# A change to a kernel

A Trainium2 kernel in raw Bass. Each change is traced through the code before it is run; then its result is given, and at the end why.

## The inputs

From the reference program:

~~~python
D_MODEL = 1024
BATCH = 1
SEQ = 2048
DEPTH = 2
CTX_LEN = 256
GRID_W = 64
N_MIXERS = 2
HGRN_HEADS = 8
HGRN_HEAD_DIM = D_MODEL // HGRN_HEADS
HGRN_WIDTH = HGRN_HEADS * HGRN_HEAD_DIM
CHUNK = 64
POOL_WINDOWS = (2, 4, 8, 16)
POOL_WIDTH = D_MODEL
POOL_GROUPS = len(POOL_WINDOWS)
POOL_GROUP_DIM = POOL_WIDTH // POOL_GROUPS
N_HGRN_LAYERS = (DEPTH + 1) // 2
N_POOL_LAYERS = DEPTH // 2
EPS = 1e-6
kernel_name = 'hybrid_hgrn2_pool_prefix_dit'
_drawn_inputs = setup_inputs
def setup_inputs(seed: int = 0) -> dict:
    key = jax.random.key(seed)
    ks = jax.random.split(key, 18)
    d, e, g = D_MODEL, HGRN_WIDTH, POOL_GROUP_DIM
    n = jax.random.normal
    return {
        'x': n(ks[0], (BATCH, SEQ, d), jnp.float32),
        'c': n(ks[1], (BATCH, d), jnp.float32),
        'ctx': n(ks[2], (BATCH, CTX_LEN, d), jnp.float32),
        'c_ctx': n(ks[3], (d,), jnp.float32),
        'ada_w': n(ks[4], (DEPTH, d, 3 * d), jnp.float32) * (0.5 * d ** -0.5),
        'ada_b': n(ks[5], (DEPTH, 3 * d), jnp.float32) * 0.02,
        'norm_w': 1.0 + 0.05 * n(ks[6], (DEPTH, d), jnp.float32),
        'hgrn_w_in': n(ks[7], (N_HGRN_LAYERS, d, 5 * e), jnp.float32) * d ** -0.5,
        'hgrn_lb_logits': 0.1 * n(ks[8], (N_HGRN_LAYERS, 2, e), jnp.float32),
        'hgrn_gnorm_w': 1.0 + 0.05 * n(ks[9], (N_HGRN_LAYERS, e), jnp.float32),
        'hgrn_w_out': n(ks[10], (N_HGRN_LAYERS, e, d), jnp.float32) * e ** -0.5,
        'pool_w_in': n(ks[11], (N_POOL_LAYERS, d, 2 * POOL_WIDTH), jnp.float32) * d ** -0.5,
        'pool_w_grp': n(ks[12], (N_POOL_LAYERS, POOL_GROUPS, g, g), jnp.float32) * g ** -0.5,
        'pool_scale': 1.0 + 0.05 * n(ks[13], (N_POOL_LAYERS, POOL_WIDTH), jnp.float32),
        'pool_w_out': n(ks[14], (N_POOL_LAYERS, POOL_WIDTH, d), jnp.float32) * POOL_WIDTH ** -0.5,
        'final_norm_w': 1.0 + 0.05 * n(ks[15], (d,), jnp.float32),
    }
def setup_inputs(seed=0):
    import zlib
    import numpy as np
    out = dict(_drawn_inputs(seed))
    spreads = {}
    factors = {'ctx': 8.0,
     'c_ctx': 8.0,
     'norm_w': 3.191,
     'hgrn_lb_logits': 8.0,
     'hgrn_gnorm_w': 5.732,
     'pool_scale': 6.186}
    for name, (base, spread) in spreads.items():
        noise = np.random.default_rng([zlib.crc32(name.encode()), seed]).standard_normal(out[name].shape)
        drawn = base * np.exp(spread * noise) if base else spread * noise
        out[name] = __import__('jax').numpy.asarray(drawn.astype(out[name].dtype))
    for name, factor in factors.items():
        out[name] = (out[name] * factor).astype(out[name].dtype)
    return out
~~~

## The kernel

This version passes the check below. Parts that the changes do not touch are left out, as marked.

~~~python
import concourse.bass as bass
from concourse import mybir
from contextlib import ExitStack
FP32 = mybir.dt.float32
FP32R = mybir.dt.float32r
BF16 = mybir.dt.bfloat16
U8 = mybir.dt.uint8
ALU = mybir.AluOpType
ACT = mybir.ActivationFunctionType
P = 128
D = 1024
KT = D // P
SEQ = 2048
CTX = 256
NCOL = CTX + SEQ
BLK = 512
NBLK = SEQ // BLK
HEADS = 8
CHUNK = 64
GRID_W = 64
WINDOWS = (2, 4, 8, 16)
EPS = 1e-6
CLAMP = 2.0 ** 60
R_ADAB, R_NORM, R_GN, R_LB, R_PS, R_C, R_CC, R_ALL = 0, 48, 64, 72, 88, 96, 104, 112
GROUPS = ([("v", "c")] + [("v", b) for b in range(NBLK)] + [("q", b) for b in range(NBLK)]
# ... lines 26 to 28 left out
NG = len(GROUPS)
SLICES = ["v", "q", "f", "b", "z"]
W_COL = {"f": 0, "b": 1, "v": 2, "q": 3, "z": 4}
NS = len(SLICES)
NHALF = 2 * NS
F0 = 9
X0 = 5
NV = 5
NX = NG - X0
NF = 10
NA = 8
LAST_OF = {k: max(i for i, g in enumerate(GROUPS) if g[0] == k) for k in SLICES}
assert NG == 23 and NX == 18
NLATE = 16
LCOL = 4 * D // NLATE
def late_pieces(st, first, top):
    if first:
        n = 4 if st == 9 else 3
        seen = range(3 * (st - 5), 3 * (st - 5) + n) if 5 <= st <= 9 else range(0)
        return seen[:1] if top else seen[1:]
    i = 2 * (st - 1) - (1 if top else 0)
    return range(i, i + 1) if 0 <= i < NLATE else range(0)
def late_sum_at(st, first):
    return {9: 0, 10: 1}.get(st) if first else {7: 0, 10: 1}.get(st)
LATE_ADD = 16
LATE_OUT = 19
def width(blk):
    return CTX if blk == "c" else BLK
def first_col(blk):
    return 0 if blk == "c" else CTX + blk * BLK
def chain_steps(fi):
    return sum(4 if i in (0, 5) else 8 for i in range(fi + 1))
NCHAIN = chain_steps(NF - 1)
AHEAD = 14
def lat(fi):
    return None if fi in (0, 5) else (fi - 1 if fi < 5 else fi - 2)
CUTS = {0: [(0, 2), (0, 3)], 5: [(0, 4), (0, 5)], 9: [(0, 6), (0, 7)],
        14: [(0, 8), (0, 9)], 19: [(1, 0), (1, 1)]}
RING = 4
def hybrid_kernel(nc, x, ctx, ada_w, ada_late, vecs, w_in, w_out, pool_w_in, pool_w_grp, pool_w_out,
                  final_w, ident_in, mask_in, inv_in, out):
    x1_d = nc.dram_tensor("x1_scratch", (SEQ, D), FP32, kind="Internal").ap()
    gt_d = nc.dram_tensor("gated_scratch", (D, SEQ), FP32, kind="Internal").ap()
    gy_d = nc.dram_tensor("pooled_scratch", (D, SEQ), FP32, kind="Internal").ap()
    gate_d = nc.dram_tensor("gate_scratch", (32, P), FP32, kind="Internal").ap()
    es = ExitStack()
    with es:
# ... lines 76 to 78 left out
        def place(name, shape, dt):
# ... lines 80 to 89 left out
            assert cursor[0] <= top, (name, cursor[0], top)
            return t
        def sem(name):
            return es.enter_context(nc.semaphore(name))
        bank = [es.enter_context(nc.psum_tensor(f"bank{i}", [P, BLK], FP32)) for i in range(8)]
        PJ0, PJ1, TB, AB, U0, U1, OB, MB = range(8)
        MROW = (U0, OB, MB, PJ1)
# ... lines 97 to 108 left out
        late = place("late", [P, 4 * KT], FP32)
        reset = place("reset", [P, BLK], BF16)
        one_col = place("one_col", [P, 1], FP32)
        held = cursor[0]
# ... lines 113 to 124 left out
        em = place("em", [P, 8], FP32)
# ... lines 126 to 132 left out
        q_t = place("q_t", [P, NBLK, BLK], FP32)
        o_t = place("o_t", [P, NBLK, BLK], FP32)
        xa = place("xa", [P, 2, BLK], FP32)
        xb = place("xb", [P, 2, BLK], FP32)
        qp = place("qp", [P, 2, BLK], FP32)
# ... lines 138 to 197 left out
        def og_tile(which, layer, i):
            if layer == 0 and i == 0:
                return og_first[which]
            return {"raw": og, "hi": og_hi, "lo": og_lo, "bf": og_bf}[which][:, i % 2, :, :]
# ... lines 202 to 212 left out
        def wo_raw(layer, k):
            if layer == 0:
                return wo_raw0[:, k, :]
            return wo_raw1a[:, k, :] if k < 4 else wo_raw1b[:, k - 4, :]
        def slot0(n):
            return hf1_at + (n + 1) * 2 * D * 4
        cursor[0] = w_at
        py = place("py", [P, 2, 2, NBLK, BLK], FP32)
# ... lines 221 to 238 left out
        def pw(which, m):
            a, b = {"hi": (pw_hi_a, pw_hi_b), "lo": (pw_lo_a, pw_lo_b), "bf": (pw_bf_a, pw_bf_b)}[which]
            return a[:, m, :, :] if m < 2 else b[:, m - 2, :, :]
# ... lines 242 to 256 left out
        def need(e, name, per, h, c):
            v = h * per + c
            if not isinstance(v, int) or v > 0:
                e.wait_ge(s[name], v)
        def heads(e, body):
            for h in range(HEADS):
                body(h, h == 0, h == HEADS - 1)
        NT0 = NCOL // P
        NTL = SEQ // P
        GT0 = [(0, 2)] + [(2 + 4 * b, 4) for b in range(NBLK)]
        def load_x0(sp, t):
            if t >= 8:
                g = next(i for i, (a, n) in enumerate(GT0) if a <= t - 8 < a + n)
                sp.wait_ge(s["tr_done"], KT * (g + 1))
            src = ctx[t * P:(t + 1) * P, :] if t < 2 else x[(t - 2) * P:(t - 1) * P, :]
            sp.dma_start(xt0[:, t % 8, :], src).then_inc(s[f"x_in{t % 8}"], 16)
        def out_bank(layer, i):
            return PJ0 if (i + layer) % 2 == 0 else OB
        def tile_of(i):
            return 4 * (NBLK - 1 - i // 4) + i % 4
        def bf_ready(e, layer, i):
            if i == 0:
                e.wait_ge(s["obf0_ready"], layer + 1)
            else:
                e.wait_ge(s["obf_ready"], (NTL - 1) * layer + i)
# ... lines 282 to 296 left out
        def store_gy(sp, g):
            for n in range(2 * NBLK):
# ... lines 299 to 304 left out
                if g == 3 and n == 2 * NBLK - 1:
                    sp.wait_ge(s["proj_done"], HEADS * NG + 64)
                    sp.dma_start(gateb[:, :], gate_d[3 * KT:4 * KT, :].rearrange("(a k) n -> a (k n)", a=1)
                                 .to_broadcast([P, D])).then_inc(s["gate_in"], 16)
                    sp.dma_start(fwb[:, :], final_w.to_broadcast([P, D])).then_inc(s["fw_in"], 16)
                sp.wait_ge(s["gy_ready"], 2 * NBLK * g + n + 1)
                if g == 3 and n == 2 * NBLK - 1:
# ... lines 312 to 322 left out
        def store_out(sp, i):
            sp.wait_ge(s["fin_act"], i + 1)
            t = tile_of(i)
            sp.dma_start(out[t * P:(t + 1) * P, :], xr[:, i % 3, :]).then_inc(s[f"out_done{i % 3}"], 16)
        def ppool_free(act, g, n):
            act.wait_ge(s["p_ready"], 1 + g * 8 + max(n - 1, 0))
        def gy_free(act, g, n):
            if n >= 2:
                act.wait_ge(s["gy_ready"], g * 8 + n - 1)
        rms_n = [0]
        def rms(act, src, junk, row, t):
            act.activation(junk, src, ACT.Square, accum_out=ssq[:, row, t:t + 1]).then_inc(s["nrm_act"], 1)
            rms_n[0] += 1
            act.wait_ge(s["nrm_act"], rms_n[0])
            act.activation(rstd[:, row, t:t + 1], ssq[:, row, t:t + 1], ACT.Ln, scale=1.0 / D,
                           bias=eps[:, 0:1]).then_inc(s["nrm_act"], 1)
            rms_n[0] += 1
            act.wait_ge(s["nrm_act"], rms_n[0])
            act.activation(rstd[:, row, t:t + 1], rstd[:, row, t:t + 1], ACT.Exp, scale=-0.5
                           ).then_inc(s["nrm_act"], 1)
            rms_n[0] += 1
        def token_stats(act, t):
            act.wait_ge(s[f"x_in{t % 8}"], 16 * (t // 8 + 1))
            rms(act, xt0[:, t % 8, :], junk0[:, :], 0, t)
        def modulate_first(act, g):
            w = GT0[g][1] * P
            for k in range(KT):
                n = KT * g + k
                act.wait_ge(s["tr_done"], n + 1)
                if n >= 2:
                    act.wait_ge(s["hf_ready"], n - 1)
                row = 1 if g == 0 else 0
                act.activation(hf0[:, n % 2, 0:w], bank[(AB, U1)[n % 2]][:, 0:w], ACT.Identity,
                               scale=gmul[:, row, k:k + 1], bias=gadd[:, row, k:k + 1]).then_inc(s["h_mod"], 1)
                if k % 2 and g + 1 < len(GT0):
                    token_stats(act, GT0[g + 1][0] + k // 2)
        @block.sync
        def _(sp):
# ... lines 361 to 363 left out
            def load_half(h, m):
                need(sp, "w_cut", NHALF, h, m - 1)
                sp.dma_start(w_raw[:, m % 2, :, :].rearrange("p k n -> p (k n)"),
                             w_in[bass.ds(h, 1), m, :, :].rearrange("a p n -> (a p) n")).then_inc(s[f"raw_in{m % 2}"], 16)
# ... lines 368 to 376 left out
            def load_late(h, i):
                need(sp, "late_acc", NLATE, h, i - 1)
                sp.dma_start(ada1[i % 2][:, :], ada_late[i % KT, bass.ds(h * 2 + i // KT, 1), :, :].rearrange("a p n -> (a p) n")
                             ).then_inc(s[f"late_in{i % 2}"], 16)
            def head(h, first, last):
                for st in range(NG):
                    for dh, m in CUTS.get(st, []):
# ... lines 384 to 401 left out
            load_gated(sp, 0, 0)
            sp.wait_ge(s["x_done"], NX * HEADS)
            sp.wait_ge(s["o_done"], NA * HEADS)
            sp.wait_ge(s["og_mul"], NBLK * HEADS)
# ... lines 406 to 417 left out
            def load_slices(g, ms):
                for m in ms:
                    n = 8 * g + m
                    if n >= 2:
                        sp.wait_ge(s["pw_cut"], n - 1)
                    sl, half = m // 2, m % 2
                    col = (0 if sl < 2 else D) + g * 2 * P + (sl % 2) * P
                    sp.dma_start(pw_raw[:, n % 2, :, :],
                                 pw_v[:, 4 * half:4 * half + 4, col:col + P]).then_inc(s[f"praw_in{n % 2}"], 16)
# ... lines 427 to 460 left out
        def _(pool):
# ... lines 462 to 464 left out
            def cut_half(h, m):
# ... lines 466 to 473 left out
                pool.tensor_tensor(w_hi[:, b, :, :], raw, zero_col[:, 0:1].unsqueeze(2).to_broadcast([P, 4, P]),
                                   ALU.add).then_inc(s["w_part"], 1)
                pool.tensor_copy(w_bf[:, b, :, :], raw).then_inc(s["w_part"], 1)
                need(pool, "w_part", 2 * NHALF, h, 2 * m + 1)
                pool.tensor_tensor(w_lo[:, b, :, :], raw, w_hi[:, b, :, :].bitcast(FP32),
                                   ALU.subtract).then_inc(s["w_cut"], 1)
            for m in range(2):
                cut_half(0, m)
            def head(h, first, last):
                for st in range(NG):
                    if first and st == NV:
# ... lines 485 to 504 left out
            def round_gated(layer):
                for i in range(1, NTL):
                    n = NTL * layer + i
                    pool.wait_ge(s[f"ot_in{i % 2}"], 16 * (n // 2 + 1))
                    if i >= 2:
                        pool.wait_ge(s["y_done"], n - 1)
                    if n == 1:
                        pool.wait_ge(s["og_ready"], NBLK * HEADS)
                    pool.tensor_copy(og_bf[:, i % 2, :, :], og[:, i % 2, :, :]).then_inc(s["obf_ready"], 1)
# ... lines 514 to 519 left out
            for n in range(32):
# ... lines 521 to 536 left out
                pool.tensor_tensor(pw("lo", m), raw, pw("hi", m).bitcast(FP32),
                                   ALU.subtract).then_inc(s["pw_cut"], 1)
            pool.wait_ge(s["gy_ready"], 32)
            round_gated(1)
        @block.scalar
        def _(act):
            act.preload_act_table_set("natural_log_exp_and_others")
            sa = [0]
            def step(ins):
                sa[0] += 1
                ins.then_inc(s["set_act"], 1)
                act.wait_ge(s["set_act"], sa[0])
            act.wait_ge(s["set_dve"], 1)
            step(act.activation(sil[:, 0, :], vcol[:, R_C:R_C + 16], ACT.Exp, scale=-1.0))
            for t in range(2):
                token_stats(act, t)
# ... lines 553 to 562 left out
            act.wait_ge(s["set_dve"], 2)
            step(act.activation(lbt[:, 2, :], lbt[:, 1, :], ACT.Exp))
            step(act.activation(lbt[:, 3, :], lbt[:, 0, :], ACT.Exp, scale=-1.0))
            act.wait_ge(s["set_dve"], 5)
            modulate_first(act, 0)
            def head(h, first, last):
                for st in range(NG):
                    if first and st < NBLK:
                        modulate_first(act, st + 1)
                    kind, blk = GROUPS[st]
                    w = width(blk)
                    need(act, "proj_done", NG, h, st + 1)
                    pj = bank[PJ0 + st % 2]
                    if kind == "v":
                        need(act, "v_tr", NV, h, st)
                        act.activation(v_t[:, 0:w], pj[:, 0:w], ACT.Copy).then_inc(s["proj_read"], 1)
                    else:
                        xi = st - X0
                        p = xi % 2
                        need(act, "x_done", NX, h, xi - 1)
                        ex = act.activation(xa[:, p, 0:w], pj[:, 0:w], ACT.Exp, scale=-1.0)
                        if kind in "qz":
                            act.activation(xb[:, p, 0:w], pj[:, 0:w], ACT.Copy).then_inc(s["proj_read"], 1)
                        else:
                            ex.then_inc(s["proj_read"], 1)
                    if last and st == NG - 1:
                        round_tile(0, 0)
                    fi = st - 1 - F0
                    if 0 <= fi < NF:
                        p = (fi + 4) % 2
                        fwd = fi < 5
                        n = 4 if fi in (0, 5) else 8
                        bc = xa[:, p, 0:n * CHUNK].rearrange("p (c t) -> p c t", t=CHUNK)
                        need(act, "scanned", NF, h, fi + 1)
                        mid = bc[:, :, CHUNK // 2 - 1] if fwd else bc[:, ::-1, CHUNK // 2]
                        act.activation(em[:, 0:n], mid, ACT.Exp).then_inc(s["small"], 1)
                        need(act, "centred", NF, h, fi + 1)
                        need(act, "small", NF, h, fi + 1)
                        act.activation(xa[:, p, 0:n * CHUNK], xb[:, p, 0:n * CHUNK], ACT.Exp).then_inc(s["e1_ready"], 1)
                        act.activation(kexp(p, n), xb[:, p, 0:n * CHUNK], ACT.Exp, scale=-1.0).then_inc(s["e_ready"], 1)
                    if X0 <= st < NG:
                        xi = st - X0
                        p = xi % 2
                        kind, blk = GROUPS[st]
                        w = width(blk)
                        need(act, "clamped", NX, h, xi + 1)
                        act.activation(xa[:, p, 0:w], xa[:, p, 0:w], ACT.Ln, bias=1.0).then_inc(s["ln1p"], 1)
                        need(act, "ln1p", NX, h, xi + 1)
                        act.activation(xa[:, p, 0:w], xa[:, p, 0:w], ACT.Exp, scale=-1.0).then_inc(s["sg_ready"], 1)
                        if kind in "fb":
                            fi = st - F0
                            o = 0 if kind == "f" else 2
                            if fi == 0:
                                need(act, "head_vec", 2, h, 1)
                                need(act, "v_tr", NV, h, NV)
                            need(act, "sg_ready", NX, h, xi + 1)
                            act.activation(xb[:, p, 0:w], xa[:, p, 0:w], ACT.Ln, scale=hv[:, o + 1:o + 2],
                                           bias=hv[:, o:o + 1]).then_inc(s["lf_ready"], 1)
                            need(act, "kt_tr", NF, h, fi - 2)
                            if fi >= 4:
                                need(act, "a_done", NA, h, sum(lat(i) is not None for i in range(fi - 2)))
                            act.activation(kp[:, fi % 3, 0:w], xa[:, p, 0:w], ACT.Identity,
                                           scale=hv[:, 6 + o // 2:7 + o // 2], bias=hv[:, o + 1:o + 2]
                                           ).then_inc(s["k_ready"], 1)
                    fi = st - (F0 + 2)
                    if 0 <= fi < NF:
                        n = 2 if fi in (0, 5) else 4
                        need(act, "kt_tr", NF, h, fi + 1)
                        need(act, "u_done", NF, h, fi - 1)
                        if fi == 0:
                            need(act, "late_acc", NLATE, h, NLATE)
                        if fi == 1:
                            need(act, "late_mm", 2, h, 2)
                        act.activation(k_tok[:, fi % 2, 0:n, :],
                                       bank[TB][:, 0:n * P].rearrange("p (a b) -> p a b", b=P),
                                       ACT.Copy).then_inc(s["kt_ready"], 1)
                    if last and st == 21:
                        act.wait_ge(s["late_row"], 1)
                        act.dma_start(gate_d, grow[:, :]).then_inc(s["gate_out"], 16)
                    fi = st - (F0 + 4)
                    if 1 <= fi < 5:
                        b = GROUPS[F0 + fi][1]
                        need(act, "o_done", NA, h, fi)
                        need(act, f"og_out{b}", 16, h, 0)
                        act.activation(o_t[:, b, :], bank[OB][:, :], ACT.Copy).then_inc(s["o_read"], 1)
                    if st in (0, 2) and not first:
                        store_gated(act, h, -2 if st == 0 else -1)
                    if st >= F0 + 12:
                        store_gated(act, h, st - (F0 + 12))
                    bi = st - (F0 + 10)
                    if 0 <= bi < NBLK:
                        b = NBLK - 1 - bi
                        need(act, "o_read", NA, h, 4 + bi + 1)
                        for j in range(4):
                            if j >= 2:
                                need(act, "sq_ready", 4 * NBLK, h, 4 * bi + j - 1)
                            act.activation(junkh[:, j % 2, :], o_t[:, b, j * P:(j + 1) * P], ACT.Square,
                                           accum_out=hss[:, j:j + 1]).then_inc(s["sq_ready"], 1)
                        need(act, "sq_ready", 4 * NBLK, h, 4 * (bi + 1))
                        need(act, "og_mul", NBLK, h, bi)
                        act.activation(hrs[:, :], hss[:, :], ACT.Ln, scale=1.0 / P, bias=eps[:, 0:1]
                                       ).then_inc(s["rs_ln"], 1)
                        need(act, "rs_ln", NBLK, h, bi + 1)
                        act.activation(hrs[:, :], hrs[:, :], ACT.Exp, scale=-0.5).then_inc(s["rs_ready"], 1)
            def round_tile(layer, i):
                n = NTL * layer + i
                act.wait_ge(s[f"ot_in{i % 2}"], 16 * (n // 2 + 1))
                if i >= 2:
                    act.wait_ge(s["y_done"], n - 1)
                act.activation(og_tile("hi", layer, i), og_tile("raw", layer, i), ACT.Copy).then_inc(s["ohi_ready"], 1)
            def store_gated(act, h, bi):
                b = (NBLK - 1 - bi) % NBLK
                need(act, "og_ready", NBLK, h, bi + 1)
                row = h * P - P if bi < 0 else h * P
                act.dma_start(gt_d[bass.ds(row, P), b * BLK:(b + 1) * BLK], o_t[:, b, :]
                              ).then_inc(s[f"og_out{b}"], 16)
            def kexp(p, n):
                return xb[:, p, 0:n * CHUNK]
            heads(act, head)
            store_gated(act, HEADS, -2)
            def round_weights(layer, ks):
                for k in ks:
                    act.wait_ge(s[f"wo_in{k // 2}"], 16 * (layer + 1))
                    act.activation(wo_hi[layer][:, k, :], wo_raw(layer, k), ACT.Copy).then_inc(s["wo_cut"], 1)
            act.activation(og_tile("bf", 0, 0), og_tile("raw", 0, 0), ACT.Copy).then_inc(s["obf0_ready"], 1)
            round_tile(0, 1)
            store_gated(act, HEADS, -1)
            for i in range(NTL + 1):
                if 0 < i < NTL - 1:
                    round_tile(0, i + 1)
                if i < NTL:
                    t = tile_of(i)
                    act.wait_ge(s["x1_ready"], i + 1)
                    act.dma_start(x1_d[t * P:(t + 1) * P, :], xr[:, i % 3, :]).then_inc(s[f"x1_out{i % 3}"], 16)
                    rms(act, xr[:, i % 3, :], xn[:, i % 2, :], 1, i)
                if i == 1:
                    act.wait_ge(s["set_dve"], 6)
                if i >= 1:
                    n = i - 1
                    for k in range(KT):
# ... lines 703 to 706 left out
                        mod = act.activation(hf1[:, n % 2, k, :], bank[TB + k // 4][:, k % 4 * P:(k % 4 + 1) * P],
                                             ACT.Identity, scale=gmul[:, 2, k:k + 1], bias=gadd[:, 2, k:k + 1])
                        if k % 4 == 3:
                            mod.then_inc(s["hf1_ready"], 1)
            for g in range(4):
                for st in range(4 * NBLK):
# ... lines 713 to 728 left out
                    else:
                        n = st - 8
                        gy_free(act, g, n)
                        act.activation(pxa[:, n % 2, :], pj[:, :], ACT.Exp, scale=-1.0)
                        act.activation(pxb[:, n % 2, :], pj[:, :], ACT.Copy).then_inc(s["proj_read"], 1)
                        act.wait_ge(s["pclamped"], g * 8 + n + 1)
                        act.activation(pxa[:, n % 2, :], pxa[:, n % 2, :], ACT.Ln, bias=1.0).then_inc(s["pln1p"], 1)
                        act.wait_ge(s["pln1p"], g * 8 + n + 1)
                        act.activation(pxa[:, n % 2, :], pxa[:, n % 2, :], ACT.Exp, scale=-1.0
                                       ).then_inc(s["psg_ready"], 1)
            round_weights(1, range(4, KT))
# ... lines 740 to 747 left out
        def _(dve):
            seq = [0]
            def step(ins):
                seq[0] += 1
                ins.then_inc(s["c1_chain"], 1)
                dve.wait_ge(s["c1_chain"], seq[0])
# ... lines 754 to 776 left out
            def normalise(t):
                dve.wait_ge(s["nrm_act"], 3 * (t + 1))
                dve.tensor_scalar(xt0[:, t % 8, :], xt0[:, t % 8, :], rstd[:, 0, t:t + 1], None,
                                  ALU.mult).then_inc(s["xn0"], 1)
            for t in range(2):
                normalise(t)
            for n in range(2 * KT):
                dve.wait_ge(s["ahi_ready"], n + 1)
                dve.tensor_tensor(ada_lo[:, n % 4, :], ada_sb[:, n // 2, n % 2, :],
                                  ada_hi[:, n % 4, :].bitcast(FP32), ALU.subtract).then_inc(s["alo_ready"], 1)
            dve.wait_ge(s["mrow_zero"], 2)
            dve.wait_ge(s["mod_done"], 2 * KT)
# ... lines 789 to 792 left out
            step(dve.reciprocal(lbt[:, 4, :], lbt[:, 4, :]))
            step(dve.tensor_tensor(lbt[:, 0, :], lbt[:, 2, :], lbt[:, 4, :], ALU.mult))
            for d in range(2):
                step(dve.tensor_copy(head_tab[:, :, 2 * d], lbt[:, 0, 8 * d:8 * d + 8]))
                step(dve.tensor_scalar(head_tab[:, :, 2 * d + 1], lbt[:, 0, 8 * d:8 * d + 8], -1.0, 1.0,
                                       ALU.mult, ALU.add))
                step(dve.tensor_scalar(head_tab[:, :, 6 + d], lbt[:, 0, 8 * d:8 * d + 8], 1.0, None,
                                       ALU.subtract))
            step(dve.tensor_copy(head_tab[:, :, 5], vcol[:, R_GN:R_GN + 8]))
            dve.tensor_copy(late[:, :], vcol[:, R_ADAB + 2 * KT:R_ADAB + 6 * KT]).then_inc(s["late_sum"], 1)
            dve.wait_ge(s["set_pe"], 2)
            m = bank[TB][:, 0:32].rearrange("p (j a) -> p j a", a=2)
            for row in range(2):
                step(dve.tensor_tensor(gadd[:, row, :], m[:, 0:KT, row], vcol[:, R_ADAB:R_ADAB + KT], ALU.add))
                step(dve.tensor_tensor(gmul[:, row, :], m[:, KT:2 * KT, row],
                                       vcol[:, R_ADAB + KT:R_ADAB + 2 * KT], ALU.add))
                dve.scalar_tensor_tensor(gmul[:, row, :], gmul[:, row, :], 1.0, vcol[:, R_NORM:R_NORM + KT],
                                         ALU.add, ALU.mult).then_inc(s["set_dve"], 1)
            def split_first(g):
                t0, nt = GT0[g]
                w, col = nt * P, t0 * P
                for k in range(KT):
# ... lines 815 to 818 left out
                    dve.tensor_tensor(h_lo[:, k, col:col + w], hf0[:, n % 2, 0:w],
                                      h_hi[:, k, col:col + w].bitcast(FP32), ALU.subtract
                                      ).then_inc(s["hf_ready"], 1)
                    if k % 2 and g + 1 < len(GT0):
                        normalise(GT0[g + 1][0] + k // 2)
            split_first(0)
            def head(h, first, last):
# ... lines 826 to 828 left out
                for st in range(NG):
                    if first and st < NBLK:
                        split_first(st + 1)
                    if first and st == F0:
                        dve.wait_ge(s["zero_done"], 5)
                    late_piece(h, late_pieces(st, first, True))
                    if st == LATE_ADD:
                        need(dve, "late_mm", 2, h, 2)
                        need(dve, "late_sum", 1, h, 1)
                        cols = late[:, bass.ds(h * 4, 4)]
                        dve.tensor_tensor(cols, cols, bank[MB][:, 0:4], ALU.add).then_inc(s["late_sum"], 1)
                    if last and st == LATE_OUT:
                        dve.wait_ge(s["late_tr"], 1)
                        dve.tensor_copy(grow[:, :], bank[MB][0:4 * KT, 0:P]).then_inc(s["late_row"], 1)
                    if st == 0 and not first:
                        normalise_out(h, -1)
                    if st >= F0 + 11:
                        normalise_out(h, st - (F0 + 11))
                    if st == 2:
                        need(dve, "og_ready", NBLK, h, 0)
                        dve.tensor_copy(hg[:, :], head_tab[:, bass.ds(h, 1), 5]).then_inc(s["head_vec"], 1)
                    if 1 <= st <= NV:
                        j = st - 1
                        nt = 2 if j == 0 else 4
                        t0 = 0 if j == 0 else 2 + 4 * (j - 1)
                        need(dve, "v_tr", NV, h, j + 1)
                        dve.tensor_copy(v_tok[:, t0:t0 + nt, :],
                                        bank[TB][:, 0:nt * P].rearrange("p (a b) -> p a b", b=P)
                                        ).then_inc(s["v_ready"], 1)
                    if st == 1 and not first:
                        gate_out(h, -1)
                    fb = st - 1 - F0
                    if 0 <= fb < NF:
                        p = (fb + 4) % 2
                        fwd = fb < 5
                        nch = 4 if fb in (0, 5) else 8
                        a3 = xa[:, p, 0:nch * CHUNK].rearrange("p (c t) -> p c t", t=CHUNK)
                        b3 = xb[:, p, 0:nch * CHUNK].rearrange("p (c t) -> p c t", t=CHUNK)
                        mid = CHUNK // 2 - 1 if fwd else CHUNK // 2
                        need(dve, "scanned", NF, h, fb + 1)
                        dve.tensor_tensor(b3, a3, a3[:, :, mid:mid + 1].to_broadcast([P, nch, CHUNK]),
                                          ALU.subtract).then_inc(s["centred"], 1)
                    if X0 <= st < NG:
                        xi = st - X0
                        px = xi % 2
                        kind, blk = GROUPS[st]
                        w = width(blk)
                        need(dve, "proj_read", NG, h, st + 1)
                        dve.tensor_scalar(xa[:, px, 0:w], xa[:, px, 0:w], CLAMP, None, ALU.min
                                          ).then_inc(s["clamped"], 1)
                    if last and st == NG - 1:
                        rest_tile(0, 0)
                    if 0 <= fb < NF:
                        need(dve, "e_ready", NF, h, fb + 1)
                        last_t = CHUNK - 1 if fwd else 0
                        e1l = a3[:, :, last_t] if fwd else a3[:, ::-1, last_t]
                        dve.tensor_copy(ge[:, fb, 1:1 + nch], e1l).then_inc(s["gates_x"], 1)
                        if fb not in (4, 9):
                            dve.tensor_copy(ge[:, fb + 1, 0:1], e1l[:, nch - 1:nch]).then_inc(s["gates_x"], 1)
                        cnt = sum(1 if i in (4, 9) else 2 for i in range(fb + 1))
                        need(dve, "gates_x", 18, h, cnt)
                        a = 1 if fb in (0, 5) else 0
                        dve.tensor_tensor(cv[:, fb, a:nch], em[:, a:nch], ge[:, fb, a:nch], ALU.mult
                                          ).then_inc(s["cv_ready"], 1)
                        if lat(fb) is not None:
                            ai = lat(fb)
                            b = GROUPS[st - 1][1]
                            need(dve, "q2_ready", NA, h, ai - 1)
                            dve.tensor_tensor(qp[:, ai % 2, :], q_t[:, b, :], xa[:, p, :], ALU.mult
                                              ).then_inc(s["qp_ready"], 1)
                        dve.tensor_tensor(kp[:, fb % 3, 0:nch * CHUNK], kp[:, fb % 3, 0:nch * CHUNK],
                                          xb[:, p, 0:nch * CHUNK], ALU.mult).then_inc(s["x_done"], 1)
                    if X0 <= st < NG:
                        need(dve, "sg_ready", NX, h, xi + 1)
                        if kind == "q":
                            dve.scalar_tensor_tensor(q_t[:, blk, :], xb[:, px, :], float(P) ** -0.5,
                                                     xa[:, px, :], ALU.mult, ALU.mult).then_inc(s["x_done"], 1)
                        elif kind == "z":
                            dve.tensor_tensor(q_t[:, blk, :], xb[:, px, :], xa[:, px, :], ALU.mult
                                              ).then_inc(s["x_done"], 1)
                        else:
                            fi = st - F0
                            need(dve, "lf_ready", NF, h, fi + 1)
                            need(dve, "k_ready", NF, h, fi + 1)
                            logs, sums = xb[:, px, 0:w], xa[:, px, 0:w]
                            if kind == "b":
                                logs, sums = logs[:, ::-1], sums[:, ::-1]
                            dve.tensor_tensor_scan(sums, reset[:, 0:w], logs, 0.0, ALU.mult, ALU.add
                                                   ).then_inc(s["scanned"], 1)
                    fi = st - (F0 + 4)
                    if fi >= 6:
                        ai = lat(fi)
                        b = GROUPS[F0 + fi][1]
                        need(dve, "o_done", NA, h, ai + 1)
                        dve.tensor_tensor(o_t[:, b, :], bank[OB][:, :], o_t[:, b, :], ALU.add
                                          ).then_inc(s["o_read"], 1)
                    fi = st - (F0 + 3)
                    if 6 <= fi < NF:
                        ai = lat(fi)
                        need(dve, "a_masked", NA, h, ai + 1)
                        need(dve, "o_done", NA, h, ai)
                        dve.tensor_tensor(asum[:, :, :], am[:, GROUPS[F0 + fi][1], :, :], am_b[:, :, :], ALU.add
                                          ).then_inc(s["a_summed"], 1)
                    if 0 <= fi < NF:
                        need(dve, "u_done", NF, h, fi + 1)
                        need(dve, "cv_ready", NF, h, fi + 1)
                        c0 = chain_steps(fi - 1) if fi else 0
                        nch = 4 if lat(fi) is None else 8
                        at = -4 if lat(fi) is None else 8 * lat(fi)
                        for n in range(nch):
                            c = n if fi < 5 else nch - 1 - n
                            u = bank[U0 + c % 2][:, (c // 2) * P:(c // 2 + 1) * P]
                            if n == nch - 1 and fi < NF - 1 and lat(fi + 1) is not None:
                                need(dve, "a_done", NA, h, lat(fi + 1) + 1)
                                need(dve, "o_done", NA, h, lat(fi + 1) - 1)
# ... lines 944 to 946 left out
                            else:
                                dve.scalar_tensor_tensor(w_st[:, (at + n + 1) % 16, :],
                                                         w_st[:, (at + n) % 16, :], cv[:, fi, n:n + 1],
                                                         u, ALU.mult, ALU.add).then_inc(s["w_step"], 1)
                    fi = st - (F0 + 2)
                    if 0 <= fi < NF and lat(fi) is not None:
                        ai = lat(fi)
                        d = 0 if ai < 4 else 1
                        if d == 1:
                            need(dve, "a_summed", 4, h, ai - 4)
                        dve.copy_predicated(am[:, ai, :, :] if d == 0 else am_b[:, :, :],
                                            mask[:, d:d + 1, :].to_broadcast([P, 4, P]),
                                            bank[AB][:, :].rearrange("p (a b) -> p a b", b=P)
                                            ).then_inc(s["a_masked"], 1)
                    if st >= F0 + 11:
                        gate_out(h, st - (F0 + 11))
                    late_piece(h, late_pieces(st, first, False))
            def late_piece(h, pieces):
                for i in pieces:
                    k, half = i % KT, i // KT
                    need(dve, f"late_in{i % 2}", 8 * NLATE, h, 16 * (i // 2 + 1))
                    if k == 0:
                        need(dve, "late_mm", 2, h, half - 1)
                        dve.tensor_scalar(lacc[:, half, :], ada1[i % 2][:, :], head_tab[:, k, 4:5], None, ALU.mult
                                          ).then_inc(s["late_acc"], 1)
                    else:
                        need(dve, "late_acc", NLATE, h, i)
                        dve.scalar_tensor_tensor(lacc[:, half, :], ada1[i % 2][:, :], head_tab[:, k, 4:5],
                                                 lacc[:, half, :], ALU.mult, ALU.add).then_inc(s["late_acc"], 1)
            def rest_tile(layer, i):
                n = NTL * layer + i
                dve.wait_ge(s["ohi_ready"], n + 1)
                dve.tensor_tensor(og_tile("lo", layer, i), og_tile("raw", layer, i), og_tile("hi", layer, i).bitcast(FP32),
                                  ALU.subtract).then_inc(s["olo_ready"], 1)
            def normalise_out(h, bi):
                b = (NBLK - 1 - bi) % NBLK
                need(dve, "rs_ready", NBLK, h, bi + 1)
                o = o_t[:, b, :].rearrange("p (a b) -> p a b", b=P)
                dve.tensor_tensor(o, o, hrs[:, :].unsqueeze(2).to_broadcast([P, 4, P]), ALU.mult
                                  ).then_inc(s["og_mul"], 1)
            def gate_out(h, bi):
                b = (NBLK - 1 - bi) % NBLK
                need(dve, "o_tr", NBLK, h, bi + 1)
                need(dve, "head_vec", 2, h, 0 if bi < 0 else 2)
                need(dve, "x_done", NX, h, NX - NBLK + bi + 1 if bi >= 0 else 0)
                dve.scalar_tensor_tensor(o_t[:, b, :], bank[MB][:, :], hg[:, 0:1], q_t[:, b, :],
                                         ALU.mult, ALU.mult).then_inc(s["og_ready"], 1)
            heads(dve, head)
            normalise_out(HEADS, -1)
            dve.wait_ge(s["late_sum"], HEADS + 1)
            step(dve.tensor_copy(gadd[:, 2, :], late[:, KT:2 * KT]))
            dve.scalar_tensor_tensor(gmul[:, 2, :], late[:, 2 * KT:3 * KT], 1.0, vcol[:, R_NORM + KT:R_NORM + 2 * KT],
                                     ALU.add, ALU.mult).then_inc(s["set_dve"], 1)
            def rest_weights(layer, ks):
                for k in ks:
                    dve.wait_ge(s["wo_cut"], KT * layer + k + 1)
                    dve.tensor_tensor(wo_lo[layer][:, k, :], wo_raw(layer, k),
                                      wo_hi[layer][:, k, :].bitcast(FP32), ALU.subtract).then_inc(s["wo_ready"], 1)
            def add_residual(layer, i):
                n = NTL * layer + i
                dve.wait_ge(s["y_done"], n + 1)
                for j in range(2):
                    y = bank[out_bank(layer, i) + j]
                    c = slice(j * BLK, (j + 1) * BLK)
                    dve.tensor_tensor(xn[:, i % 2, c], y[:, :], gateb[:, c], ALU.mult).then_inc(s["yg_ready"], 1)
                dve.wait_ge(s[f"xr_in{i % 3}"], 16 * (layer * len(range(i % 3, NTL, 3)) + i // 3 + 1))
                dve.wait_ge(s["yg_ready"], 2 * n + 2)
                dve.tensor_tensor(xr[:, i % 3, :], xr[:, i % 3, :], xn[:, i % 2, :], ALU.add).then_inc(s["x1_ready"], 1)
            rest_weights(0, range(KT))
            rest_tile(0, 1)
# ... lines 1017 to 1020 left out
            for i in range(NTL + 1):
                if 0 < i < NTL - 1:
                    rest_tile(0, i + 1)
                if i < NTL:
# ... lines 1025 to 1028 left out
                    dve.tensor_scalar(xn[:, i % 2, :], xr[:, i % 3, :], rstd[:, 1, i:i + 1], None,
                                      ALU.mult).then_inc(s["xn_ready"], 1)
                if i >= 1:
                    n = i - 1
                    slot, cols = n // 4, slice(n % 4 * P, (n % 4 + 1) * P)
                    for j in range(2):
# ... lines 1035 to 1038 left out
                        dve.tensor_tensor(h1_lo[:, slot, ks, cols], hf1[:, n % 2, ks, :],
                                          h1_hi[:, slot, ks, cols].bitcast(FP32), ALU.subtract).then_inc(s["h1_ready"], 1)
            dve.wait_ge(s["inv_in"], 16)
            pc = [0]
            def link(ins):
                pc[0] += 1
                ins.then_inc(s["pl_chain"], 1)
                dve.wait_ge(s["pl_chain"], pc[0])
            def pool_group(g, w):
                for st in range(4 * NBLK):
# ... lines 1049 to 1074 left out
                    else:
                        n = st - 8
                        o = sl - 2
                        if n < NBLK:
                            for oo in range(2):
                                dve.wait_ge(s["y_mm"], 8 * g + 2 * n + 2)
                                dve.tensor_scalar(py[:, g % 2, oo, b, :], bank[U0 + oo][:, :],
                                                  vcol[:, R_PS + 2 * g + oo:R_PS + 2 * g + oo + 1], None,
                                                  ALU.mult).then_inc(s["y_read"], 1)
                        dve.wait_ge(s["proj_read"], HEADS * NG + 16 * g + st + 1)
                        dve.tensor_scalar(pxa[:, n % 2, :], pxa[:, n % 2, :], CLAMP, None, ALU.min
# ... lines 1086 to 1091 left out
                        dve.tensor_tensor(py[:, g % 2, o, b, :], py[:, g % 2, o, b, :], pxb[:, n % 2, :],
                                          ALU.mult).then_inc(s["gy_ready"], 1)
            for g, w in enumerate(WINDOWS):
                pool_group(g, w)
# ... lines 1096 to 1098 left out
            for i in range(NTL):
# ... lines 1100 to 1104 left out
                dve.scalar_tensor_tensor(xr[:, i % 3, :], xr[:, i % 3, :], rstd[:, 2, i:i + 1], fwb[:, :],
                                         ALU.mult, ALU.mult).then_inc(s["fin_act"], 1)
        @block.tensor
        def _(pe):
            def wide_parts(out_ap, hi, lo, m_hi, start):
                pe.matmul(out_ap, hi, m_hi, start=start, stop=False)
                pe.matmul(out_ap, lo, m_hi, start=False, stop=False)
            def narrow_part(out_ap, bf, m_lo, stop):
                return pe.matmul(out_ap, bf, m_lo, start=False, stop=stop)
# ... lines 1114 to 1132 left out
            def transposes(n0, ks, tiles, src, done, ready, ready_sem, hf_sem, banks):
                pe.wait_ge(ready_sem, ready)
                for k in ks:
                    n = n0 + k
                    if n >= 2:
                        pe.wait_ge(hf_sem, n - 1)
                    for i, t in enumerate(tiles):
                        last = pe.transpose(bank[banks[n % 2]][:, i * P:(i + 1) * P],
                                            src[:, t % 8, k * P:(k + 1) * P], ident[:, :])
                    last.then_inc(done, 1)
            def transpose_first(g, ks):
                t0, nt = GT0[g]
                transposes(KT * g, ks, range(t0, t0 + nt), xt0, s["tr_done"], t0 + nt, s["xn0"], s["h_mod"],
                           (AB, U1))
            transpose_first(0, range(KT))
            def project_wide(h, st, first):
                kind, blk = GROUPS[st]
                sl = SLICES.index(kind)
# ... lines 1151 to 1162 left out
            def project_narrow(h, st):
                kind, blk = GROUPS[st]
                sl = SLICES.index(kind)
                w, col = width(blk), first_col(blk)
                pj = bank[PJ0 + st % 2][:, 0:w]
                for k in range(KT):
                    b = (NHALF * h + 2 * sl + k // 4) % RING
                    last = narrow_part(pj, w_bf[:, b, k % 4, :], h_lo[:, k, col:col + w], k == KT - 1)
                last.then_inc(s["proj_done"], 1)
            def turn_out(h, bi):
                b = (NBLK - 1 - bi) % NBLK
                need(pe, "og_mul", NBLK, h, bi + 1)
                need(pe, "og_ready", NBLK, h, bi)
                for j in range(4):
                    last = pe.transpose(bank[MB][:, j * P:(j + 1) * P], o_t[:, b, j * P:(j + 1) * P], ident[:, :])
                last.then_inc(s["o_tr"], 1)
            def head(h, first, last_head):
                for st in range(NG):
                    if st <= AHEAD:
# ... lines 1182 to 1315 left out
            def mix_group(g, i):
                par, b = g % 2, NBLK - 1 - i
                if i == 0:
                    pe.wait_ge(s[f"wgrp_in{par}"], g // 2 * 16 + 16)
                pe.wait_ge(s["p_ready"], 1 + g * 8 + NBLK + i + 1)
                if i:
                    pe.wait_ge(s["y_read"], g * 8 + 2 * i)
                for o in range(2):
                    for k in range(2):
                        last = pe.matmul(bank[U0 + o][:, :], wgrp[:, par, k, o * P:(o + 1) * P],
                                         py[:, par, k, b, :], start=(k == 0), stop=(k == 1))
                    last.then_inc(s["y_mm"], 1)
# ... lines 1328 to 1354 left out
def kernel(**inputs):
# ... lines 1356 to 1387 left out
    for name, v in host:
        v = _np.ascontiguousarray(v)
        arrays[f"in_{name}"] = v
        args.append(nc.dram_tensor(f"in_{name}", v.shape, _mybir.dt.from_np(v.dtype), kind="ExternalInput").ap())
    args.append(nc.dram_tensor("out_0", (SEQ, D), FP32, kind="ExternalOutput").ap())
# ... lines 1393 to 1396 left out
~~~

## The check

Each version is built for the chip and then run in the instruction-level simulator with its race detector on. The run must end, and the outputs must be finite and agree with the reference within bounds. A version can fail by a data race, a semaphore race, a deadlock, NaN or inf, wrong values, a read of memory that it has not written, or a refusal by the build. The simulator fills memory that was never written with NaN and refuses most reads of bytes that still belong to an earlier tile.

## Change 1, to the kernel above

~~~diff
--- before.py
+++ after.py
@@ -49,7 +49,7 @@
     i = 2 * (st - 1) - (1 if top else 0)
     return range(i, i + 1) if 0 <= i < NLATE else range(0)
 def late_sum_at(st, first):
-    return {9: 0, 10: 1}.get(st) if first else {7: 0, 10: 1}.get(st)
+    return {10: 0, 11: 1}.get(st) if first else {7: 0, 10: 1}.get(st)
 LATE_ADD = 16
 LATE_OUT = 19
 def width(blk):
@@ -896,6 +896,7 @@
                             need(dve, "q2_ready", NA, h, ai - 1)
                             dve.tensor_tensor(qp[:, ai % 2, :], q_t[:, b, :], xa[:, p, :], ALU.mult
                                               ).then_inc(s["qp_ready"], 1)
+                        need(dve, "k_ready", NF, h, fb + 1)
                         dve.tensor_tensor(kp[:, fb % 3, 0:nch * CHUNK], kp[:, fb % 3, 0:nch * CHUNK],
                                           xb[:, p, 0:nch * CHUNK], ALU.mult).then_inc(s["x_done"], 1)
                     if X0 <= st < NG:
@@ -909,7 +910,6 @@
                         else:
                             fi = st - F0
                             need(dve, "lf_ready", NF, h, fi + 1)
-                            need(dve, "k_ready", NF, h, fi + 1)
                             logs, sums = xb[:, px, 0:w], xa[:, px, 0:w]
                             if kind == "b":
                                 logs, sums = logs[:, ::-1], sums[:, ::-1]
~~~

### Trace

1. The diff, hunk by hunk.
   - `late_sum_at`: for the first head the two late sums move from stages 9 and 10 to 10 and 11. It touches `lacc`, bank `MB` and `late_mm`.
   - VectorE adds `need(dve, "k_ready", NF, h, fb + 1)` before the in-place `kp` multiply.
   - VectorE loses `need(dve, "k_ready", NF, h, fi + 1)` before `tensor_tensor_scan`, which touches `xa` and `xb` at parity `px`.

2. First hunk, producers. With `first`, `late_pieces` gives pieces 0-2 at stage 5, 3-5 at 6, 6-8 at 7, 9-11 at 8 and 12-15 at 9. All 16 are therefore issued by the end of stage 9. Half 0 ends with piece 7 (stage 7) and half 1 with piece 15 (stage 9). Sums at 10 and 11 come later than both.

3. First hunk, consumers. Could the later sum close a cycle? ScalarE waits for `late_mm` at 2 when `fi == 1` in `st - (F0 + 2)`, which is stage 12. VectorE waits for it at `LATE_ADD = 16`. For head 0, `late_piece` asks only for `half - 1`, that is -1 or 0, so no wait is emitted. TensorE's stage 11 precedes its stage 12. The TensorE body of `head` is left out, so the exact slot within stage 11 is not visible; no printed wait holds stage 11 behind stage 12's `k_tok` copy.

4. `MB` occupancy. Up to the end of the heads, the printed users are the setup row, the late sums, the `cols` add at 16, the `grow` copy at 19 in the last head, and `turn_out`/`gate_out`, whose first `rs_ready` comes from stage 19. None of the printed ones falls between stages 9 and 11 of head 0. The hunk shows no fault.

5. Second hunk, the added wait. At `fb = 0` (stage 10, head 0) it asks for `k_ready >= 1`; at `fb = 5` (stage 15) for 6; at `fb = 9` (stage 19) for 10. The increment for block `fi` comes from ScalarE in stage `F0 + fi`. ScalarE's `e_ready` for the same block is issued one stage later on a strict FIFO, and VectorE already waits for `e_ready` at `fb + 1`. The wait adds no cycle. It orders the write of `kp[:, fb % 3, ...]` before the multiply that reads it, so `kp` remains covered.

6. Third hunk: does the removed wait protect anything besides `kp`? ScalarE for block `fi` issues, in order:
   - `act.activation(xb[:, p, 0:w], xa[:, p, 0:w], ACT.Ln, ...)` with `lf_ready`;
   - `need(act, "kt_tr", NF, h, fi - 2)` and, from `fi >= 4`, an `a_done` wait;
   - `act.activation(kp[:, fi % 3, 0:w], xa[:, p, 0:w], ACT.Identity, ...)` with `k_ready`.
   
   The last one reads `xa[:, p]`, the sigmoid.

7. VectorE in the same stage has `logs, sums = xb[:, px, 0:w], xa[:, px, 0:w]`, and the scan writes `sums`. Both sides use `xi = st - X0`, parity `xi % 2`. At stage 9, `xi = 4`, so parity is 0, `w = 256`: ScalarE reads `xa[:, 0, 0:256]` into `kp[:, 0]` while the scan writes `xa[:, 0, 0:256]`. At stage 14, `fi = 5`, `xi = 9`, parity 1, again 256 columns. At stage 18, `fi = 9`, `xi = 13`, parity 1, 512 columns.

8. Could another wait order that read before the scan? Before the scan, VectorE holds `sg_ready >= xi + 1`, met before the Ln, and `lf_ready >= fi + 1`, met when the Ln completes. Both increments sit ahead of the `kp` activation on ScalarE. `clamped` and `proj_read` are older still. `x_done` is VectorE's own. The `e_ready` wait in that stage concerns block `fi - 1`, whose increment also precedes the current `kp` activation. Nothing printed carries the completion of the current `k_ready` to the scan.

9. Does ScalarE in turn wait for the scan before reading? It waits for `scanned` only in the next stage, for `em`. The pair is unordered both ways. The Trainium skill's overview states that engines run in parallel and synchronize only through semaphores. From `fi >= 4` the extra `kt_tr` and `a_done` waits can delay the read further, so the scan may overwrite the sigmoid with running log sums first.

10. The other `xa` and `xb` accesses: the scan's input `xb` is covered by `lf_ready`; `centred` and `em` follow `scanned`. Only the sigmoid read lost its cover.

11. Weighing. The late sums and the added wait look harmless. The removed wait leaves a ScalarE read and a VectorE write of the same `xa` bytes unordered in every forward and backward block of every head, first at stage 9 of head 0. Wrong `kp` values are a possible consequence, but the race detector should meet the unordered pair first. The forecast is a data race on `xa`.

Verdict before the run: it fails with a data race (chance of passing: 3 in 100).

### Result

The version failed with a data race.

~~~text
RaceCondition: Single-core race (core 0)
WRITE(xa_80) without proper synchronization with prior op READ(xa_80) which is Activation instruction #141, but this WRITE is only synchronized with Activation instructions through #140.
Prior Instruction I-2353 : ACT Activation out=[dt.float32@kp_77_set:[[1536, 128], [1, 256]]] in=[dt.float32@xa_80_set:[[1024, 128], [1, 256]], dt.float32@hv_57_set+1:[[8, 128], [1, 1]], dt.float32@hv_57_set+6:[[8, 128], [1, 1]], 0] func=ActivationFunctionType.Identity  update:S[k_ready]++1
Current Instruction I-6354 : DVE TensorScalarPtr wait:S[lf_ready]>=1 out=[dt.float32@xa_80_set:[[1024, 128], [1, 256]]] in=[dt.bfloat16@reset_62_set:[[512, 128], [1, 256]], 0, dt.float32@xb_81_set:[[1024, 128], [1, 256]]] op0=AluOpType.mult reverse0=False op1=AluOpType.add reverse1=False apply_transpose=False is_tensor_scalar_addr=False is_scalar_tensor_tensor=True is_tensor_tensor_scan=True negate_second_output=False  update:S[scanned]++1
~~~

## Why change 1 failed

Another version passed the same check. Against the failing version (the hunks that bear on the fault; 5 others are left out):

~~~diff
--- before.py
+++ after.py
@@ -894,11 +889,10 @@
                             ai = lat(fb)
                             b = GROUPS[st - 1][1]
                             need(dve, "q2_ready", NA, h, ai - 1)
-                            dve.tensor_tensor(qp[:, ai % 2, :], q_t[:, b, :], xa[:, p, :], ALU.mult
+                            dve.tensor_tensor(qp[:, ai % 2, :], q_t[:, b, :], xb[:, p, :], ALU.mult
                                               ).then_inc(s["qp_ready"], 1)
-                        need(dve, "k_ready", NF, h, fb + 1)
                         dve.tensor_tensor(kp[:, fb % 3, 0:nch * CHUNK], kp[:, fb % 3, 0:nch * CHUNK],
-                                          xb[:, p, 0:nch * CHUNK], ALU.mult).then_inc(s["x_done"], 1)
+                                          xa[:, p, 0:nch * CHUNK], ALU.mult).then_inc(s["x_done"], 1)
                     if X0 <= st < NG:
                         need(dve, "sg_ready", NX, h, xi + 1)
                         if kind == "q":
@@ -910,11 +904,16 @@
                         else:
                             fi = st - F0
                             need(dve, "lf_ready", NF, h, fi + 1)
-                            logs, sums = xb[:, px, 0:w], xa[:, px, 0:w]
-                            if kind == "b":
-                                logs, sums = logs[:, ::-1], sums[:, ::-1]
-                            dve.tensor_tensor_scan(sums, reset[:, 0:w], logs, 0.0, ALU.mult, ALU.add
+                            sums = xb[:, px, 0:w] if kind == "f" else xb[:, px, 0:w][:, ::-1]
+                            dve.tensor_tensor_scan(sums, reset[:, 0:w], sums, 0.0, ALU.mult, ALU.add
                                                    ).then_inc(s["scanned"], 1)
+                            a3 = xa[:, px, 0:w].rearrange("p (c t) -> p c t", t=CHUNK)
+                            b3 = xb[:, px, 0:w].rearrange("p (c t) -> p c t", t=CHUNK)
+                            mid = CHUNK // 2 - 1 if kind == "f" else CHUNK // 2
+                            need(dve, "k_ready", NF, h, fi + 1)
+                            need(dve, "scanned", NF, h, fi + 1)
+                            dve.tensor_tensor(a3, b3, b3[:, :, mid:mid + 1].to_broadcast([P, w // CHUNK, CHUNK]),
+                                              ALU.subtract).then_inc(s["centred"], 1)
                     fi = st - (F0 + 4)
                     if fi >= 6:
                         ai = lat(fi)
~~~

ScalarE issues the `ACT.Ln` into `xb` that increments `lf_ready`. After it comes the `ACT.Identity` that reads the sigmoid in `xa[:, p, 0:w]`, writes `kp` and increments `k_ready`. VectorE's `tensor_tensor_scan` overwrites those `xa` bytes (`sums`). Change 1 removed `need(dve, "k_ready", NF, h, fi + 1)` before the scan, which left `lf_ready >= 1` as the last ScalarE wait. That covers instruction #140, while the read is #141, I-2353, and the write is I-6354. At stage 9, `xi = 4`, so both use parity 0 and 256 columns. The added wait sits before the `kp` multiply one stage later, too late for `xa`. The kernel before the change was protected by the removed line.

In the repair the scan runs in place on `xb`, so it no longer touches the sigmoid. The first VectorE write to `xa` after the sigmoid is made is the centring subtract, placed behind `need(dve, "k_ready", NF, h, fi + 1)`. That cures the race.

The deciding rule is in the message and in the Trainium skill's overview: engines are ordered only by semaphores, and unsynced concurrent access to the same memory is a real hazard. A chip could be harmed too, since ScalarE may build `kp` from running log sums. Whether the timing shows it is not run.

The trace in hindsight. The forecast was right, by the real cause. Steps 6 to 8 decided it: they name the read behind `k_ready`, the scan's write, parity 0 and 256 columns, and show `lf_ready` to be incremented too early.

One step has a false detail. Step 9 says "From `fi >= 4` the extra `kt_tr` and `a_done` waits". In head 0 `need(act, "kt_tr", NF, h, fi - 2)` already waits at `fi = 3`, and in later heads at every block; only `a_done` starts at 4.

Step 3 rested partly on TensorE's left-out `head` body. The result stops at stage 9 and so does not test the later sums; 5 hunks of the near version's diff are left out, so it is not visible whether that version keeps the moved sums, and the doubt stays open. The trace named no second fault.

To carry over. When a semaphore wait is moved later because its named product (`kp`) is read later, check also what the signalling instruction reads: here the wait guarded the reuse of its input `xa` by another engine's write.
